# A change to a kernel

A Trainium2 kernel in raw Bass. Each change is traced through the code before it is run; then its result is given, and at the end why.

## The inputs

From the reference program:

~~~python
D_MODEL = 1024
BATCH = 1
SEQ = 512
DEPTH = 2
GRID_W = 64
CTX_LEN = 256
EPS = 1e-6
ROPE_THETA = 10000.0
Q_BLOCK = 128
MIX_HALF = D_MODEL // 2
HEAD_DIM = 64
GQA_Q_HEADS = MIX_HALF // HEAD_DIM
GQA_KV_HEADS = GQA_Q_HEADS // 4
GQA_IN = (GQA_Q_HEADS + 2 * GQA_KV_HEADS) * HEAD_DIM
HG_DK = 128
HG_DV = 128
HG_HEADS = MIX_HALF // HG_DV
HG_W = HG_HEADS * HG_DK
HG_IN = 5 * HG_W
GLA_CHUNK = 64
MLA_HEADS = MIX_HALF // HEAD_DIM
MLA_NOPE = 64
MLA_ROPE = 32
MLA_V = 64
MLA_Q_RANK = 384
MLA_KV_RANK = 256
MLA_IN = MLA_Q_RANK + MLA_KV_RANK + MLA_ROPE
S5_WIDTH = MIX_HALF
S5_GROUP = 16
S5_GROUPS = S5_WIDTH // S5_GROUP
S5_STATE = 64
EVEN_IN = GQA_IN + HG_IN
ODD_IN = MLA_IN + S5_WIDTH
MIX_OUT = 2 * MIX_HALF
PEER_HEADS = 8
PEER_KEYS = 128
N_EXPERTS = PEER_KEYS * PEER_KEYS
PEER_TOPK = 16
PEER_QDIM = 256
PEER_HALF = PEER_QDIM // 2
PEER_BLOCK = 128
N_EVEN = (DEPTH + 1) // 2
N_ODD = DEPTH // 2
kernel_name = 'hybrid_gqa_hgrn2_mla_s5_peer_dit'
~~~

The reference program's inputs, by name, type and shape:

~~~text
x: float32 [1, 512, 1024]
c: float32 [1, 1024]
ctx: float32 [1, 256, 1024]
c_ctx: float32 [1024]
ada_w: float32 [2, 1024, 6144]
ada_b: float32 [2, 6144]
norm1_g: float32 [2, 1024]
norm2_g: float32 [2, 1024]
ev_w_in: float32 [1, 1024, 3328]
ev_w_out: float32 [1, 1024, 1024]
gqa_qn_g: float32 [1, 64]
gqa_kn_g: float32 [1, 64]
hg_lb_logits: float32 [2, 2, 512]
hg_onorm_g: float32 [1, 128]
od_w_in: float32 [1, 1024, 1184]
od_w_out: float32 [1, 1024, 1024]
mla_qa_g: float32 [1, 384]
mla_w_qup: float32 [1, 384, 768]
mla_kva_g: float32 [1, 256]
mla_w_kvup: float32 [1, 256, 1024]
s5_a_re: float32 [1, 2, 32, 64]
s5_a_im: float32 [1, 2, 32, 64]
s5_log_dt: float32 [1, 2, 32]
s5_b_re: float32 [1, 2, 32, 64, 16]
s5_b_im: float32 [1, 2, 32, 64, 16]
s5_c_re: float32 [1, 2, 32, 16, 64]
s5_c_im: float32 [1, 2, 32, 16, 64]
s5_d: float32 [1, 512]
s5_w_glu: float32 [1, 512, 512]
s5_b_glu: float32 [1, 512]
peer_wq: float32 [2, 1024, 2048]
peer_keys: float32 [2, 8, 2, 128, 128]
peer_u: float32 [2, 16384, 1024]
peer_v: float32 [2, 16384, 1024]
final_g: float32 [1024]
~~~

## The kernel

This version passes the check below. Parts that the changes do not touch are left out, as marked.

~~~python
from contextlib import ExitStack
import numpy as np
import concourse.bass as bass
from concourse import mybir
F32 = mybir.dt.float32
F32R = mybir.dt.float32r
U32 = mybir.dt.uint32
ACT = mybir.ActivationFunctionType
ALU = mybir.AluOpType
AX = mybir.AxisListType
P = 128
D = 1024
# ... lines 13 to 27 left out
PEER_H, KEYS, TOPK, QDIM = 8, 128, 16, 256
SLOTS = PEER_H * TOPK
EXPERTS = KEYS * KEYS
# ... lines 31 to 40 left out
class Steps:
    def __init__(self, engine, sem):
        self.engine, self.sem, self.n = engine, sem, 0
    def __call__(self, instruction):
        instruction.then_inc(self.sem, 1)
        self.n += 1
    def settle(self):
        self.engine.wait_ge(self.sem, self.n)
class Arena:
# ... lines 50 to 59 left out
    def sem(self, *names):
        if not self.sems:
            Arena.stages += 1
            self.stack.callback(self.clear)
        base = FIRST_SEM + (Arena.stages % 2) * SEM_BANK
        for name in names:
            assert len(self.sems) < SEM_BANK
            self.sems.append(self.nc.alloc_semaphore(Arena.fresh(name), num=base + len(self.sems)))
        got = self.sems[-len(names):]
        return got[0] if len(got) == 1 else got
    def clear(self):
        base = FIRST_SEM + (Arena.stages % 2) * SEM_BANK
        self.nc.gpsimd.sem_clear(range(base, base + len(self.sems)))
        for sem in self.sems:
            self.nc.release_semaphore(sem)
    def block(self):
        return self.stack.enter_context(self.nc.Block())
class ModPiece:
    def __init__(self, a, g, units, ring, sums, turned, width=BANK, rows=None):
        self.g, self.units, self.ring, self.sums, self.at = g, units, ring, sums, turned
        self.width, self.tiles = width, width // P
        self.n, self.slots = len(units), min(len(ring), len(units))
        self.rows = a.sb("mod_rows", [P, 2, width]) if rows is None else rows
        self.loaded = [a.sem(f"mod_loaded{r}") for r in range(self.slots)]
        self.cleared, self.summed, self.row_ready, self.turned, self.scaled = a.sem(
            "mod_cleared", "mod_summed", "mod_row_ready", "mod_turned", "mod_scaled")
    def load(self, engine, j):
        if j >= self.slots:
            engine.wait_ge(self.summed, j - self.slots + 1)
        layer, u = self.units[j]
        src = self.g.d["ada_w"][layer].rearrange("(k p) n -> p k n", p=P)
        engine.dma_start(self.ring[j % self.slots][:], src[:, :, u * self.width:(u + 1) * self.width])\
            .then_inc(self.loaded[j % self.slots], 16)
    def clear(self, nc, dve):
        nc.vector.memset(self.g.ps[:, self.sums:self.sums + self.width], 0.0).then_inc(self.cleared, 1)
    def products(self, nc, pe, j):
        pe.wait_ge(self.loaded[j % self.slots], 16 * (j // self.slots + 1))
# ... lines 97 to 100 left out
        for k in range(DK):
            rows = slice(32 * (k % 4), 32 * (k % 4) + 2)
            last = nc.tensor.matmul(self.g.ps[rows, self.sums:self.sums + self.width], self.g.cond[:, k],
                                    self.ring[j % self.slots][:, k], start=(k < 4), stop=(k >= 4))
        last.then_inc(self.summed, 1)
    def keep_row(self, nc, act, j):
        act.wait_ge(self.summed, j + 1)
        if j >= 2:
            act.wait_ge(self.turned, j - 1)
        nc.scalar.copy(self.rows[:, j % 2], self.g.ps[:, self.sums:self.sums + self.width])\
            .then_inc(self.row_ready, 1)
    def to_channels(self, nc, pe, j):
# ... lines 113 to 117 left out
        last.then_inc(self.turned, 1)
    def keep(self, nc, dve):
        g, n = self.g, self.tiles
        own = Steps(dve, self.scaled)
        dve.wait_ge(self.turned, self.n)
        for j, (layer, u) in enumerate(self.units):
            own(nc.vector.tensor_tensor(
                g.mod[:, layer, n * u:n * u + n, :],
                g.ps[:, self.at + 2 * n * j:self.at + 2 * n * j + 2 * n].rearrange("p (m s) -> p m s", s=2),
                g.ada_b[:, 48 * layer + n * u:48 * layer + n * u + n].unsqueeze(2).to_broadcast([P, n, 2]), ALU.add))
        own.settle()
        for layer, u in self.units:
            end = n * (u + 1)
            if end not in (16, 40):
                continue
            which, norm, part = (0, "norm1", 1) if end == 16 else (1, "norm2", 4)
            at = VEC[norm][0] + 8 * layer
            gs = g.gs[:, layer, which]
            own(nc.vector.tensor_scalar(gs, g.mod[:, layer, 8 * part:8 * part + 8, :], 1.0, None, ALU.add))
            own.settle()
            own(nc.vector.tensor_tensor(gs, gs, g.vec[:, at:at + 8].unsqueeze(2).to_broadcast([P, 8, 2]), ALU.mult))
            own.settle()
def stage_load_tokens(nc, g):
    with ExitStack() as stack:
# ... lines 142 to 145 left out
        const_loaded, rows_loaded = a.sem("const_loaded", "rows_loaded")
        tile_loaded = [a.sem(f"tile_loaded{j}") for j in range(T // P)]
        transposed, evacuated_v, evacuated_s = a.sem("transposed", "evacuated_v", "evacuated_s")
        rows_turned, vec_ready, cond_ready, pick_ready = a.sem(
# ... lines 150 to 188 left out
        def _(dve):
# ... lines 190 to 203 left out
            mod.keep(nc, dve)
        @block.scalar
        def _(act):
# ... lines 207 to 224 left out
            for j in range(T // P):
                act.wait_ge(transposed, j + 1)
                src = ps[:, (j % 2) * 1024 + 512:(j % 2) * 1024 + 1024].rearrange("p (k t) -> p k t", t=P)
                nc.scalar.copy(g.x_t[:, 4:8, j * P:(j + 1) * P], src).then_inc(evacuated_s, 1)
# ... lines 229 to 235 left out
def stage_norm(nc, g, layer, which, t0, hi, lo, room, w_view, blocks, latents_first=False, later=None):
# ... lines 237 to 245 left out
    with ExitStack() as stack:
# ... lines 247 to 250 left out
        turned = sq[:, 1].rearrange("p (m t) -> p m t", t=P)
        squared, added, summed, root_in, rooted, turn_in, spread = a.sem(
            "squared", "added", "summed", "root_in", "rooted", "turn_in", "spread")
        scaled, hi_ready, w_loaded = a.sem("scaled", "hi_ready", "w_loaded")
        own_v = a.sem("own_v")
# ... lines 256 to 270 left out
        def _(act):
# ... lines 272 to 275 left out
            for k in range(DK):
                for i, (s, b, e) in enumerate(streams):
                    act.wait_ge(scaled, len(streams) * k + i + 1)
                    nc.scalar.activation(hi[:, k, cols(b, e)], x_n[:, k % 2, cols(b, e)], ACT.Identity,
                                         bias=g.mod[:, layer, shift + k, s:s + 1]).then_inc(hi_ready, 1)
# ... lines 281 to 283 left out
        def _(pe):
# ... lines 285 to 290 left out
            for b, e in halves(n):
                last = nc.tensor.matmul(ps[:, SPREAD + b:SPREAD + e], g.ones_d[:],
                                        turned[:, b // P:e // P].rearrange("p m t -> p (m t)"), start=True, stop=True)
# ... lines 294 to 301 left out
        def _(dve):
# ... lines 303 to 317 left out
            nc.vector.tensor_tensor(turned, g.ident[:].unsqueeze(1).to_broadcast([P, tiles, P]),
                                    rstd[:].unsqueeze(2).to_broadcast([P, tiles, P]), ALU.mult).then_inc(turn_in, 1)
            dve.wait_ge(spread, 1)
            def scale(k):
# ... lines 322 to 333 left out
            scale(0)
            for k in range(DK):
                if k + 1 < DK:
                    if k:
                        own.settle()
                    scale(k + 1)
                dve.wait_ge(scaled, len(streams) * (k + 1))
                remainder(k)
            if mod:
                mod.keep(nc, dve)
# ... lines 344 to 348 left out
def stage_project_split(nc, g, name, h_hi, h_lo, w_view, blocks, room, kc=DK):
    RING, SLOTS_PS = W_RING, 4
    widest = max(cols for _, cols, _ in blocks)
    units = [(b, kind, place, out) for b, (_, _, us) in enumerate(blocks) for kind, place, out in us]
    with ExitStack() as stack:
# ... lines 354 to 357 left out
        w_loaded = [a.sem(f"w_loaded{r}") for r in range(RING)]
        w_used, hi_ready, lo_ready, summed, kept_v, kept_s = a.sem("w_used", "hi_ready", "lo_ready", "summed",
# ... lines 360 to 370 left out
        def _(pe):
            for u, (b, kind, place, _) in enumerate(units):
# ... lines 373 to 377 left out
                for k in range(kc):
                    for i, (w, h) in enumerate(((w_hi, h_hi), (w_hi, h_lo), (w_lo, h_hi))):
                        start, stop = k == 0 and i == 0, k == kc - 1 and i == 2
                        if kind != "tokens":
                            m = min(P, cols - place)
                            t0 = CTX if kind == "latents" else 0
# ... lines 384 to 393 left out
        def result(u):
            b, kind, place, _ = units[u]
            at = (u % SLOTS_PS) * 2 * BANK
            cols = blocks[b][1]
            if kind != "tokens":
                return ps[0:min(P, cols - place), at:at + h_hi.shape[2] - (CTX if kind == "latents" else 0)]
# ... lines 400 to 420 left out
        def _(act):
            def hi(b):
# ... lines 423 to 425 left out
                nc.scalar.copy(of_block(w_hi, b), of_block(w_raw, b)).then_inc(hi_ready, 1)
            for b in range(min(RING, len(blocks))):
                hi(b)
            for u in range(len(units)):
                if u % 2:
                    act.wait_ge(summed, u + 1)
                    nc.scalar.copy(units[u][3], result(u)).then_inc(kept_s, 1)
# ... lines 433 to 436 left out
def column_blocks(c0, units):
    return [(c0 + P * m, 2 * P, [(kind, place - P * m, out) for kind, place, out in units[m:m + 2]])
# ... lines 439 to 441 left out
def stage_gqa_heads(nc, g, proj, q_t, k_t, spare, later):
    NT, NH, N = T // P, GQA_Q + GQA_KV, (GQA_Q + GQA_KV) * HEAD
    with ExitStack() as stack:
# ... lines 445 to 451 left out
        loaded, root_in, rooted, ready, transposed, kept, own_v = a.sem(
            "loaded", "root_in", "rooted", "ready", "transposed", "kept", "own_v")
# ... lines 454 to 457 left out
        def _(sp):
            sp.dma_start(gain[:, 0, :], g.d["gqa_qn_g"].to_broadcast([P, HEAD])).then_inc(loaded, 16)
            sp.dma_start(gain[:, 1, :], g.d["gqa_kn_g"].to_broadcast([P, HEAD])).then_inc(loaded, 16)
# ... lines 461 to 464 left out
        def _(dve):
# ... lines 466 to 477 left out
            for t in range(NT):
                own(nc.vector.tensor_tensor(sq[:, t].rearrange("p (h c) -> p h c", c=HEAD),
                                            proj[:, t, 0:N].rearrange("p (h c) -> p h c", c=HEAD),
                                            rstd[:, t].unsqueeze(2).to_broadcast([P, NH, HEAD]), ALU.mult))
            dve.wait_ge(loaded, 48)
            own.settle()
            for which, h0, nh in ((0, 0, GQA_Q), (1, GQA_Q, GQA_KV)):
                cols = slice(h0 * HEAD, (h0 + nh) * HEAD)
                for out, lo, hi in ((heads, 0, 2), (sq, 2, NT)):
                    for t in range(lo, hi):
                        own(nc.vector.tensor_tensor(out[:, t, cols].rearrange("p (h c) -> p h c", c=HEAD),
                                                    sq[:, t, cols].rearrange("p (h c) -> p h c", c=HEAD),
                                                    gain[:, which, :].unsqueeze(1).to_broadcast([P, nh, HEAD]),
# ... lines 491 to 493 left out
            for t in range(2, NT):
                for axis in range(2):
                    def half(x, i):
                        return x[:, t].rearrange("p (h a i c) -> p h a i c", a=2, i=2, c=16)[:, :, axis, i, :]
                    cos, sin = (rope[:, w, t - 2, axis, :].unsqueeze(1).to_broadcast([P, NH, 16]) for w in range(2))
# ... lines 499 to 511 left out
            mod.keep(nc, dve)
        @block.tensor
        def _(pe):
            for t in range(NT):
# ... lines 516 to 520 left out
                if t >= 3:
                    pe.wait_ge(kept, t - 2)
# ... lines 523 to 532 left out
        def _(act):
            act.wait_ge(root_in, 1)
            nc.scalar.activation(rstd[:], rstd[:], ACT.Sqrt).then_inc(rooted, 1)
            for t in range(NT):
# ... lines 537 to 540 left out
                nc.scalar.copy(q_t[:, :, t * P:(t + 1) * P],
                               ps[:, at:at + 4 * P].rearrange("p (j t) -> p j t", t=P))
                nc.scalar.copy(k_t[:, t * P:(t + 1) * P], ps[:, at + 4 * P:at + 5 * P]).then_inc(kept, 1)
            for j in range(NT // 2, mod.n):
                mod.keep_row(nc, act, j)
def stage_attention(nc, g, units):
    widest = max(u[1].shape[1] for u in units)
    with ExitStack() as stack:
# ... lines 549 to 554 left out
        scores_ready, max_ready, exps_ready, probs_ready, transposed, probs_t_ready, mixed, out_kept, own_v = a.sem(
# ... lines 556 to 640 left out
        def _(act):
            def exps(u):
# ... lines 643 to 648 left out
                nc.scalar.activation(probs[:, u % 4, 0:n], scores_at(u, 0, n), ACT.Exp,
                                     bias=neg_max[:, u % 2], accum_out=sums[:, u % 2]).then_inc(exps_ready, 1)
            def keep_turned(u):
# ... lines 652 to 655 left out
                nc.scalar.copy(probs_t[:, u % 4, 0:n], ps[:, TURN:TURN + n]).then_inc(probs_t_ready, 1)
# ... lines 657 to 664 left out
def build(nc, d, out, until=99, keep=None):
# ... lines 666 to 671 left out
    g.keep = keep
# ... lines 673 to 694 left out
def stage_hgrn2_gates(nc, g, hg, forget, keep_k, cum, spare, later):
    N = HG_HEADS * T
    with ExitStack() as stack:
        a = Arena(nc, stack)
        lb = a.sb("lb", [P, 5, 2, HG_HEADS])
        gate_ready, sig_ready, f_ready, log_ready, lb_in, lb_exp, own_v, cum_done = a.sem(
# ... lines 701 to 705 left out
        at = VEC["lb"][0]
# ... lines 707 to 733 left out
        def _(dve):
# ... lines 735 to 775 left out
            mod.keep(nc, dve)
def stage_hgrn2_scan(nc, g, hg, hg_v, keep_k, cum, y_t):
# ... lines 778 to 780 left out
    with ExitStack() as stack:
# ... lines 782 to 794 left out
        (mask_loaded, expo_in, expo_out, z_ready, multiplied, k_turned, k_tok_ready, gram_ready, pairs_ready,
         out_ready, out_kept, update_ready, state_ready, own_v) = a.sem(
            "mask_loaded", "expo_in", "expo_out", "z_ready", "multiplied", "k_turned", "k_tok_ready", "gram_ready",
# ... lines 798 to 802 left out
        def sides(m, x, d):
            v = x.rearrange("p (b i t) -> p b i t", i=2, t=m)
            r = v[:, :, 0, m - 1:m] if d == 0 else v[:, :, 1, 0:1]
            return v[:, :, 1 - d, :], v[:, :, d, :], r.to_broadcast([P, T // (2 * m), m])
# ... lines 807 to 814 left out
        def _(act):
# ... lines 816 to 822 left out
            for u, (d, h) in enumerate(units):
                act.wait_ge(k_turned, u + 1)
                nc.scalar.copy(k_tok[:], ps[:, TURN:TURN + T]).then_inc(k_tok_ready, 1)
                for i, c in enumerate(orders[d]):
                    if u + 1 < len(units):
                        exponentials(u + 1, shares[i])
                    if d == 0:
                        act.wait_ge(out_ready, u * NC + i + 1)
                        nc.scalar.copy(y_t[:, 4 + h, c * P:(c + 1) * P], ps[:, OUT:OUT + P]).then_inc(out_kept, 1)
        @block.gpsimd
        def _(pool):
            for u, (d, h) in enumerate(units):
# ... lines 835 to 837 left out
                for e in range(E):
                    x = expo[:, e % 2]
                    pool.wait_ge(expo_out, u * E + e + 1)
                    if e < len(HG_LEVELS):
                        m = HG_LEVELS[e]
                        nc.gpsimd.tensor_tensor(sides(m, z_of[u % 2][:, e], d)[1], sides(m, x, d)[1],
                                                sides(m, k, d)[1], ALU.mult).then_inc(multiplied, 1)
                    elif e == len(HG_LEVELS):
                        nc.gpsimd.tensor_tensor(q_dec_of[u % 2], x, q, ALU.mult).then_inc(multiplied, 1)
                    else:
                        if u:
                            pool.wait_ge(k_turned, u)
                        nc.gpsimd.tensor_tensor(k_dec[:], x, k, ALU.mult).then_inc(multiplied, 1)
        @block.vector
        def _(dve):
            own = Steps(dve, own_v)
            def prepare(u, steps):
# ... lines 855 to 859 left out
                def differences(e):
                    if u or e >= 2:
                        own.settle()
                        dve.wait_ge(multiplied, u * E + e - 1 if e else u * E)
# ... lines 864 to 872 left out
                    else:
                        nc.vector.tensor_tensor(x.rearrange("p (n t) -> p n t", t=P), last_of.to_broadcast([P, NC, P]),
# ... lines 875 to 879 left out
                for e in steps:
# ... lines 881 to 891 left out
                    elif e == len(HG_LEVELS):
                        own(nc.vector.tensor_copy(last_dec.unsqueeze(2),
# ... lines 894 to 927 left out
        def _(pe):
            for u, (d, h) in enumerate(units):
                unit = d * 4 + h
                z, q_dec = z_of[u % 2], q_dec_of[u % 2]
                pe.wait_ge(multiplied, (u + 1) * E)
# ... lines 933 to 972 left out
def stage_hgrn2_readout(nc, g, hg, y_t, w, w_rows):
    with ExitStack() as stack:
# ... lines 975 to 979 left out
        turned = sq[:].rearrange("p h (m t) -> p h m t", t=P)
        squared, summed, root_in, rooted, turn_in, spread, silu_ready, normed, w_loaded, own_v = a.sem(
# ... lines 982 to 999 left out
        def _(pe):
# ... lines 1001 to 1007 left out
            for h in range(HG_HEADS):
                pe.wait_ge(turn_in, h + 1)
                for lo, hi in halves(T):
                    last = nc.tensor.matmul(ps[:, h * 1024 + lo:h * 1024 + hi], g.ones_d[:],
                                            turned[:, h, lo // P:hi // P].rearrange("p m t -> p (m t)"),
# ... lines 1013 to 1015 left out
        def _(dve):
# ... lines 1017 to 1025 left out
            for h in range(HG_HEADS):
                nc.vector.tensor_tensor(turned[:, h], g.ident[:].unsqueeze(1).to_broadcast([P, NT, P]),
                                        rstd[:, h].unsqueeze(2).to_broadcast([P, NT, P]), ALU.mult).then_inc(turn_in, 1)
# ... lines 1029 to 1042 left out
def stage_mix_out(nc, g, layer, y_t, t0, w):
    n = T - t0
    with ExitStack() as stack:
# ... lines 1046 to 1050 left out
        y_hi_ready, y_lo_ready, w_hi_ready, w_lo_ready, summed, kept = a.sem(
            "y_hi_ready", "y_lo_ready", "w_hi_ready", "w_lo_ready", "summed", "kept")
# ... lines 1053 to 1057 left out
        def _(pe):
            for m in range(DK):
                pe.wait_ge(w_lo_ready, m + 1)
                if m >= 4:
                    pe.wait_ge(kept, m - 3)
# ... lines 1063 to 1072 left out
        def _(act):
            def round_w(m):
                if m >= 2:
                    act.wait_ge(summed, m - 1)
                nc.scalar.copy(w_hi[:, m % 2], block_of(m)).then_inc(w_hi_ready, 1)
            round_w(0)
            for k in range(DK):
                nc.scalar.copy(y_hi[:, k], y_t[:, k]).then_inc(y_hi_ready, 1)
# ... lines 1081 to 1083 left out
        def _(dve):
# ... lines 1085 to 1094 left out
            for m in range(DK):
# ... lines 1096 to 1106 left out
                last.then_inc(kept, 1)
def stage_scores(nc, g, layer, q_t, scores_d, x_d, n):
    NT, G2 = n // P, 2 * PEER_H
    with ExitStack() as stack:
# ... lines 1111 to 1114 left out
        loaded, keys_turned, keys_ready, scored, score_ready = a.sem(
            "loaded", "keys_turned", "keys_ready", "scored", "score_ready")
        stored = [a.sem(f"stored{b}") for b in range(2)]
        x_stored = a.sem("x_stored")
# ... lines 1119 to 1146 left out
        def _(act):
            act.wait_ge(keys_turned, 1)
            nc.scalar.copy(keys_t[:], ps[:, 0:4 * BANK].rearrange("p (g n) -> p g n", n=P)).then_inc(keys_ready, 1)
            for t in range(NT):
# ... lines 1151 to 1154 left out
                nc.scalar.copy(score[:, t % 2], ps[:, at:at + 4 * BANK].rearrange("p (g n) -> p g n", n=P))\
                    .then_inc(score_ready, 1)
TB, QUAD, HOTS, GROUP = 32, 4, 4, 4
U_RING, V_RING, V_ROWS = 8, 16, 8
ROUTE_STEPS = 31
class Turns:
    def __init__(self, n, dense):
# ... lines 1162 to 1166 left out
        self.quads = dense * P // QUAD
        self.tile_us = 1.25 + 8 * dense * P * 0.0017 + 1.2 * self.quads / KEYS
# ... lines 1169 to 1172 left out
        steps += [(self.normal_row(self.order.index(d)), 1, "slots", d) for d in range(dense)]
        steps += [(self.quad_row(q), 2, "quad", q) for q in range(self.quads)]
        self.events, self.at = {}, {}
        for row, _, kind, i in sorted(steps):
            self.events.setdefault(min(self.expert_tile(row) + 1, KEYS), []).append((kind, i))
            if kind != "second":
                self.at[kind, i] = len(self.at)
# ... lines 1180 to 1183 left out
    def quad_row(self, q):
        ready = self.normal_row(self.order.index(q // (P // QUAD))) + 8
        return max(int(self.first + self.step * q), ready + q % (P // QUAD) // 2)
# ... lines 1187 to 1193 left out
def stage_peer_activate(nc, g, layer, hi, lo, scores_d, acts_d, table, plan, expert, weight):
    NT, G2, ND, NG = plan.tiles, 2 * PEER_H, plan.dense * P, plan.fetched
    rows_of_u = g.d["peer_u"].rearrange("l e d -> (l e) d")
    u_rows = g.d["peer_u"][layer].rearrange("(a b) d -> a b d", b=KEYS)
    HALF = DK // 2
    with ExitStack() as stack:
        a = Arena(nc, stack)
        room = g.x_t[:].rearrange("p k t -> p (k t)")
        score = room[:, 0:2048].rearrange("p (g n) -> p g n", n=P)
        rest = room[:, 2048:4096].rearrange("p (g n) -> p g n", n=P)
        cand = room[:, 4096:6144].rearrange("p (h c) -> p h c", h=PEER_H)
        cand_rest = room[:, 2048:4096].rearrange("p (h c) -> p h c", h=PEER_H)
        hot = room[:, 4096:6144].rearrange("p (s a) -> p s a", a=TOPK)
        best = a.sb("best", [P, G2, TOPK])
        best_at = a.sb("best_at", [P, G2, TOPK], U32)
        best_key = a.sb("best_key", [P, G2, TOPK])
        top = a.sb("top", [P, PEER_H, TOPK])
        top_at = a.sb("top_at", [P, PEER_H, TOPK], U32)
        pick = best_at[:].rearrange("p (i h) k -> p i (h k)", i=2)
        pick_f = best[:].rearrange("p (i h) k -> p i (h k)", i=2)
        found = a.sb("found", [P, 2, SLOTS])
        gate = a.sb("gate", [P, 2 + NG, PEER_H, TOPK])
        gate_sum = a.sb("gate_sum", [P, PEER_H, 1])
        slots = a.sb("slots", [P, 3, ND])
        iota = a.sb("iota", [P, P])
        ident_r = a.sb("ident_r", [P, P], F32R)
        first_hot = a.sb("first_hot", [P, HOTS, QUAD, P])
        gate_hot = a.sb("gate_hot", [P, HOTS, QUAD, P])
        part = a.sb("part", [P, 2, P, TB])
        ring = a.sb("rows", [P, U_RING, D])
        h = a.sb("h_dense", [P, DK, ND])
        u_raw = a.sb("u_raw", [P, 2, D])
        u_t = a.sb("u_t", [P, 2, D])
        acts = a.sb("acts", [P, 2, ND])
        (loaded, ident_ready, score_loaded, score_used, routed, soft_in, soft_out, slots_ready, h_turned, consumed,
# ... lines 1229 to 1236 stand in the diff
        for r in range(U_RING):
            g.fetch_rounds[r] += plan.rows // U_RING
        block = a.block()
        ps = g.ps
        TURN, ACTS, GATE, H = 0, 2 * BANK, 4 * BANK, 6 * BANK
        def gate_of(t):
            return t % 2 if t < plan.dense else 2 + t - plan.dense
        def gate_bank(event):
            at = GATE + plan.at[event] % 2 * BANK
            return ps[:, at:at + BANK]
        def due(i):
            return plan.events.get(i, [])
        @block.sync
        def _(sp):
            def load(i):
                if i >= 2:
                    sp.wait_ge(turned, 2 * (i - 2) + 2)
                sp.dma_start(u_raw[:, i % 2:i % 2 + 1], u_rows[:, i:i + 1, :]).then_inc(u_loaded[i % 2], 16)
            def store(i):
                sp.wait_ge(gelued, i + 1)
                sp.dma_start(acts_d[i], acts[:, i % 2]).then_inc(acts_stored[i % 2], 16)
            def store_parts(events):
                for kind, q in events:
                    if kind == "quad" and q % (TB // QUAD) == TB // QUAD - 1:
                        at = q // (TB // QUAD)
                        sp.wait_ge(kept, plan.at[kind, q] + 1)
                        sp.dma_start(table[:, at], part[:, at % 2]).then_inc(part_stored[at % 2], 16)
# ... lines 1264 to 1267 left out
            sp.dma_start(iota[:], g.d["k_iota"]).then_inc(loaded, 16)
            for i in range(KEYS):
                if i + 2 < KEYS:
# ... lines 1271 to 1279 left out
                if i:
                    store_parts(due(i - 1))
            store(KEYS - 1)
            store_parts(due(KEYS - 1) + due(KEYS))
            for r in range(2):
                sp.wait_ge(acts_stored[r], 16 * KEYS // 2)
# ... lines 1286 to 1301 left out
        def _(pe):
            def turn(i, half):
                if half == 0:
                    pe.wait_ge(u_loaded[i % 2], 16 * (i // 2 + 1))
                if i:
                    pe.wait_ge(ut_ready, 2 * i + half - 1)
# ... lines 1308 to 1310 left out
                last.then_inc(turned, 1)
            def products(i, half):
                pe.wait_ge(ut_ready, 2 * i + half + 1)
                if half == 0 and i >= 2:
                    pe.wait_ge(gelued, i - 1)
                out = ps[:, ACTS + i % 2 * BANK:ACTS + i % 2 * BANK + ND]
                for k in range(half * HALF, (half + 1) * HALF):
                    last = nc.tensor.matmul(out, u_t[:, i % 2, k * P:(k + 1) * P], h[:, k], start=(k == 0),
                                            stop=(k == DK - 1))
                if half:
                    last.then_inc(acted, 1)
            def turn_h(j):
                if j:
                    pe.wait_ge(consumed, j * SLOTS)
                t = plan.dense + j
                for k in range(DK):
                    out = ps[:, H + k * P:H + (k + 1) * P]
                    nc.tensor.matmul(out, hi[:, k, t * P:(t + 1) * P], ident_r[:], start=True, stop=False)
                    last = nc.tensor.matmul(out, lo[:, k, t * P:(t + 1) * P], ident_r[:], start=False, stop=True)
                last.then_inc(h_turned, 1)
            def gates(events):
                for event in events:
                    kind, q = event
                    if kind == "second":
                        turn_h(q)
                        continue
                    out = gate_bank(event)
                    if plan.at[event] >= 2:
                        pe.wait_ge(kept, plan.at[event] - 1)
                    if kind == "slots":
                        pe.wait_ge(slots_ready, q + 1)
                        for c, what in enumerate((found[:, 0], found[:, 1],
                                                  gate[:, gate_of(q)].rearrange("p h k -> p (h k)"))):
# ... lines 1344 to 1349 stand in the diff
                    last.then_inc(multiplied, 1)
            pe.wait_ge(ident_ready, 1)
            turn_h(0)
            turn(0, 0)
            turn(0, 1)
            pe.wait_ge(h_ready, 1)
            for i in range(KEYS):
                if i + 1 < KEYS:
                    turn(i + 1, 0)
                products(i, 0)
                gates(due(i))
                if i + 1 < KEYS:
                    turn(i + 1, 1)
                products(i, 1)
            gates(due(KEYS))
        @block.scalar
        def _(act):
            def turned_out(i, half):
                act.wait_ge(turned, 2 * i + half + 1)
                if i >= 2:
                    act.wait_ge(acted, i - 1)
                c = half * HALF * P
                nc.scalar.copy(u_t[:, i % 2, c:c + BANK], ps[:, TURN + c:TURN + c + BANK]).then_inc(ut_ready, 1)
            def gelu(i):
                act.wait_ge(acted, i + 1)
                if i >= 2:
                    act.wait_ge(acts_stored[i % 2], 16 * (i // 2))
                at = ACTS + i % 2 * BANK
                nc.scalar.activation(acts[:, i % 2], ps[:, at:at + ND], ACT.Gelu).then_inc(gelued, 1)
            def keep(events):
                for event in events:
                    kind, q = event
                    if kind == "second":
                        continue
# ... lines 1384 to 1402 stand in the diff
            for i in range(KEYS):
                if i:
                    gelu(i - 1)
                if i + 1 < KEYS:
                    turned_out(i + 1, 0)
# ... lines 1408 to 1419 stand in the diff
        def _(dve):
            own = Steps(dve, own_v)
            def first_eight(values, without, out, at, groups):
                own.settle()
                for i in groups:
                    own(nc.vector.match_replace(without[:, i], out[:, i, 0:8], values[:, i], LOWEST))
                    own(nc.vector.max_index(at[:, i, 0:8], out[:, i, 0:8], values[:, i]))
            def maxima(values, out, k, groups):
                own.settle()
                for i in groups:
                    own(nc.vector.max(out[:, i, k:k + 8], values[:, i]))
            def indices(values, out, at, groups):
                own.settle()
                for i in groups:
                    own(nc.vector.max_index(at[:, i, 8:16], out[:, i, 8:16], values[:, i]))
            def lookup(i, step):
                own.settle()
                if step == 0:
                    own(nc.vector.tensor_tensor(hot, pick_f[:, i].unsqueeze(2).to_broadcast([P, SLOTS, TOPK]),
                                                iota[:, 0:TOPK].unsqueeze(1).to_broadcast([P, SLOTS, TOPK]),
                                                ALU.is_equal))
                elif step == 1:
                    h4 = hot.rearrange("p (h k) a -> p h k a", h=PEER_H)
                    keys_of = best_key[:].rearrange("p (h s) k -> p h s k", s=2)
                    own(nc.vector.tensor_tensor(h4, h4, keys_of[:, :, i, :].unsqueeze(2)
                                                .to_broadcast([P, PEER_H, TOPK, TOPK]), ALU.mult))
                else:
                    own(nc.vector.tensor_reduce(found[:, i], hot, AX.X, ALU.add))
            def route(rank, step):
# ... lines 1449 to 1461 left out
                elif step == 16:
# ... lines 1463 to 1466 left out
                    own(nc.vector.tensor_tensor(cand.rearrange("p h (a b) -> p h a b", a=TOPK),
                                                sides[:, :, 0, :].unsqueeze(3).to_broadcast([P, PEER_H, TOPK, TOPK]),
                                                sides[:, :, 1, :].unsqueeze(2).to_broadcast([P, PEER_H, TOPK, TOPK]),
# ... lines 1470 to 1476 left out
                elif step < 25:
                    indices(cand_rest, top, top_at, half)
                    if step == 24:
                        own.settle()
                        nc.vector.tensor_tensor(gate[:, gate_of(t)], top[:], top[:, :, 0:1].to_broadcast([P, PEER_H, TOPK]),
# ... lines 1482 to 1489 left out
                elif step < 28:
                    before = [d for d in plan.order[:rank] if d < plan.dense]
                    if step == 27 and before:
                        dve.wait_ge(multiplied, plan.at["slots", before[-1]] + 1)
                    lookup(0, step - 25)
                    if step == 27:
                        lookup(1, 0)
                elif step < 30:
                    lookup(1, step - 27)
                elif t >= plan.dense:
                    own.settle()
                    own(nc.vector.tensor_scalar(found[:, 0], found[:, 0], float(KEYS), float(layer * EXPERTS),
                                                ALU.mult, ALU.add))
                    own.settle()
                    own(nc.vector.tensor_tensor(found[:, 0], found[:, 0], found[:, 1], ALU.add))
                    own.settle()
                    nc.vector.tensor_copy(expert[:, t - plan.dense], found[:, 0]).then_inc(routed, 1)
            def normalise(rank):
                t = plan.order[rank]
                dve.wait_ge(soft_out, rank + 1)
                own(nc.vector.tensor_reduce(gate_sum[:], gate[:, gate_of(t)], AX.X, ALU.add))
                own.settle()
                own(nc.vector.reciprocal(gate_sum[:], gate_sum[:]))
                own.settle()
                own(nc.vector.tensor_tensor(gate[:, gate_of(t)], gate[:, gate_of(t)], gate_sum[:].to_broadcast([P, PEER_H, TOPK]),
                                            ALU.mult))
                if t < plan.dense:
                    own.settle()
                    dve.sem_inc(slots_ready, 1)
            def one_hots(q):
                b = q % HOTS
                if q % (P // QUAD) == 0:
                    dve.wait_ge(kept, plan.at["slots", q // (P // QUAD)] + 1)
# ... lines 1523 to 1531 stand in the diff
                last.then_inc(hot_ready, 1)
            nc.vector.tensor_tensor(h[:], hi[:, :, 0:ND].bitcast(F32), lo[:, :, 0:ND].bitcast(F32), ALU.add)\
                .then_inc(h_ready, 1)
            dve.wait_ge(loaded, 16)
            for step in range(ROUTE_STEPS):
                route(0, step)
            q = 0
            for s in range(plan.end):
                if s < plan.rows:
                    j = s // SLOTS
                    if s % SLOTS == 0:
                        dve.wait_ge(h_turned, j + 1)
                    row = ring[:, s % U_RING, :]
                    dve.wait_ge(fetched[s % U_RING], 16 * (rounds[s % U_RING] + s // U_RING + 1))
                    nc.vector.tensor_tensor_reduce(
                        out=row, in0=row, in1=ps[:, H:H + D], scale=1.0, scalar=0.0, op0=ALU.mult, op1=ALU.add,
                        accum_out=weight[:, j, s % SLOTS:s % SLOTS + 1]).then_inc(consumed, 1)
                if s == 10:
                    normalise(0)
                rank, step = s // 32 + 1, s % 32
                if rank < NT and step < ROUTE_STEPS:
                    route(rank, step)
                for past in range(1, NT):
                    if s == plan.normal_row(past):
                        normalise(past)
                while q < plan.quads and plan.quad_row(q) <= s:
                    one_hots(q)
                    q += 1
# ... lines 1560 to 1564 left out
def stage_peer_mix(nc, g, layer, acts_d, table, x_d, plan, expert, weight, spans):
    ND, NG = plan.dense * P, plan.fetched
    GROUPS, BANKS, PER = KEYS // GROUP, 4, plan.rows // (KEYS // GROUP)
    RESIDENT = ND * DK <= BANKS * BANK
    rows_of_v = g.d["peer_v"].rearrange("l e d -> (l e) d")
    v_rows = g.d["peer_v"][layer].rearrange("(a b) d -> a b d", b=KEYS)
    with ExitStack() as stack:
# ... lines 1572 to 1577 left out
        weighted, y_done, y_added, x_loaded, consumed, half_kept, summed, y_turned, added = a.sem(
            "weighted", "y_done", "y_added", "x_loaded", "consumed", "half_kept", "summed", "y_turned", "added")
        v_loaded, acts_loaded = ([a.sem(f"{name}{r}") for r in range(V_ROWS)] for name in ("v_loaded", "acts_loaded"))
        gates_loaded = [a.sem(f"gates_loaded{q}") for q in range(2)]
# ... lines 1582 to 1598 left out
        def _(sp):
            for j in range(KEYS):
# ... lines 1601 to 1622 left out
        def _(act):
            for t in range(NG):
                act.wait_ge(consumed, (t + 1) * SLOTS)
                nc.scalar.copy(y_tok[:, t], acc(0)).then_inc(half_kept, 1)
        @block.tensor
        def _(pe):
# ... lines 1629 to 1634 left out
            for i in range(GROUPS):
                if RESIDENT:
                    for j in range(i * GROUP, (i + 1) * GROUP):
                        ready(j)
                        for m in range(DK):
                            last = product(j, m, j == 0 and m * ND % BANK == 0,
                                           j == KEYS - 1 and (m + 1) * ND % BANK == 0)
# ... lines 1642 to 1722 left out
def stage_rms_channels(nc, g, x, kc, gain, factor=1.0):
    n = x.shape[2]
    with ExitStack() as stack:
# ... lines 1726 to 1729 left out
        turned = a.sb("rstd_diagonal", [P, tiles, P])
        squared, summed, root_in, rooted, turn_in, spread, own_v = a.sem(
# ... lines 1732 to 1742 left out
        def _(pe):
# ... lines 1744 to 1751 left out
            for lo, hi in halves(n):
                last = nc.tensor.matmul(ps[:, SPREAD + lo:SPREAD + hi], g.ones_d[:],
                                        turned[:, lo // P:hi // P].rearrange("p m t -> p (m t)"),
# ... lines 1755 to 1757 left out
        def _(dve):
# ... lines 1759 to 1770 left out
            nc.vector.tensor_tensor(turned[:], g.ident[:].unsqueeze(1).to_broadcast([P, tiles, P]),
                                    rstd[:].unsqueeze(2).to_broadcast([P, tiles, P]), ALU.mult).then_inc(turn_in, 1)
# ... lines 1773 to 1776 left out
def stage_mla_heads(nc, g, q_a, kv_a, k_rope, q_t, k_t, v_tok):
    QH, KH = MLA_NOPE + MLA_ROPE, MLA_NOPE + MLA_V
    NQ, NK = MLA_QR // P, MLA_KVR // P
    with ExitStack() as stack:
# ... lines 1781 to 1789 left out
        loaded, product, kept, kept_v, swapped, swap_free, k_ready, own_v = a.sem(
            "loaded", "product", "kept", "kept_v", "swapped", "swap_free", "k_ready", "own_v")
# ... lines 1792 to 1815 left out
        def _(pe):
            pe.wait_ge(loaded, 64)
            for u, (heads, m, n, _) in enumerate(units):
                at = (u % 3) * 1024
                if u >= 3:
                    pe.wait_ge(kept, u - 2)
# ... lines 1822 to 1830 left out
            pe.wait_ge(kept, len(units))
# ... lines 1832 to 1839 left out
        def _(act):
            for u, (heads, m, n, outs) in enumerate(units):
                act.wait_ge(product, u + 1)
                for c, out in enumerate(outs):
                    if c % 2 == 0:
                        last = nc.scalar.copy(out, ps[c * m:(c + 1) * m, (u % 3) * 1024:(u % 3) * 1024 + n])
                last.then_inc(kept, 1)
            act.wait_ge(k_ready, 1)
            for h in range(MLA_H):
                nc.scalar.copy(k_t[64:96, h, :], k_turned[:])
        @block.vector
        def _(dve):
# ... lines 1852 to 1861 left out
            dve.wait_ge(kept, len(units))
# ... lines 1863 to 1880 left out
def stage_s5_parameters(nc, g, rate, turns, b_t, c_t):
    N = 2 * S5_TILES
    with ExitStack() as stack:
# ... lines 1884 to 1895 left out
        loaded, spread, turned, par_ready, trig_in, trig_out, own_v, pad_ready, pad_turned, pad_kept = a.sem(
            "loaded", "spread", "turned", "par_ready", "trig_in", "trig_out", "own_v", "pad_ready", "pad_turned",
# ... lines 1898 to 1921 left out
        def _(pe):
            pe.wait_ge(spread, 1)
            nc.tensor.transpose(ps[:, 0:3 * N], rows[:], g.ident[:3 * N, :3 * N]).then_inc(turned, 1)
# ... lines 1925 to 1933 left out
        def _(act):
# ... lines 1935 to 1938 left out
            nc.scalar.activation(f[:, 4], turns[:], ACT.Sin, scale=TWO_PI).then_inc(trig_out, 1)
            nc.scalar.activation(f[:, 5], turns[:], ACT.Sin, scale=TWO_PI / 2).then_inc(trig_out, 1)
            for n, (m, part, d, j) in enumerate(jobs):
# ... lines 1942 to 1944 left out
                if m == "b":
                    nc.scalar.copy(b_t[:, part, tiles, :], src).then_inc(pad_kept, 1)
                elif part == 0:
                    nc.scalar.copy(c_t[:, 0, tiles, :], src)
# ... lines 1949 to 1952 left out
        def _(dve):
            own = Steps(dve, own_v)
            dve.wait_ge(loaded, n_loads)
            nc.vector.tensor_copy(rows[2 * N:3 * N, :].rearrange("r (g p) -> r g p", g=2),
                                  dt_rows[2 * N:3 * N, :].unsqueeze(2).to_broadcast([N, 2, S5_P])).then_inc(spread, 1)
            dve.wait_ge(turned, 1)
# ... lines 1959 to 1998 left out
            re = f[:, 9].unsqueeze(2).to_broadcast([P, N, S5_C])
            im = f[:, 11].unsqueeze(2).to_broadcast([P, N, S5_C])
# ... lines 2001 to 2006 left out
            for n, (m, part, d, j) in enumerate(jobs):
                if n >= 2:
                    dve.wait_ge(pad_turned, n - 1)
                if m == "b":
                    tiles = slice(d * S5_TILES + 4 * j, d * S5_TILES + 4 * j + 4)
                    last = tt(padded[:, n % 2].rearrange("p i (g c) -> p i g c", g=8),
                              b_eff[:, part, tiles].unsqueeze(2).to_broadcast([P, 4, 8, S5_C]),
                              b_mask[:].unsqueeze(3).to_broadcast([P, 4, 8, S5_C]), ALU.mult)
                else:
                    last = tt(padded[:, n % 2].rearrange("p i (g s) -> p (i g) s", g=2),
                              c_nat[:, part, d * 4 + j].unsqueeze(1).to_broadcast([P, 8, S5_P]),
                              c_mask[:].unsqueeze(2).to_broadcast([P, 8, S5_P]), ALU.mult)
                last.then_inc(pad_ready, 1)
def stage_s5_scan(nc, g, u_t, rate, turns, b_t, c_t, z_t, later):
    units = [(j, i, d) for j in range(4) for i in range(4) for d in range(2)]
    with ExitStack() as stack:
# ... lines 2023 to 2033 left out
        (loaded, rounding_ready, phase_made, phase_rounded, phase_ready, half_ready, sq_ready, trig_ready, bu_ready, bu_used, scanned, prods_ready, y_ready,
         y_read, own_v, phase_used, d_added) = a.sem(
# ... lines 2036 to 2080 left out
        def _(act):
            def phases(n):
# ... lines 2083 to 2088 left out
                nc.scalar.activation(phase[:, n % 2], tau[:, d], ACT.Copy, scale=turns[:, unit:unit + 1])\
                    .then_inc(phase_made, 1)
                act.wait_ge(phase_made, n + 1)
                nc.scalar.activation(whole[:], phase[:, n % 2], ACT.Identity, bias=to_whole[:])\
# ... lines 2093 to 2096 left out
            for n in range(len(units)):
# ... lines 2098 to 2103 left out
                nc.scalar.activation(sin[:, b], phase[:, b], ACT.Sin, scale=-TWO_PI)
                nc.scalar.activation(cos[:, b], phase[:, b], ACT.Sin, scale=TWO_PI / 2).then_inc(half_ready, 1)
# ... lines 2106 to 2108 left out
                nc.scalar.activation(cos[:, b], cos[:, b], ACT.Identity, bias=1.0, scale=-2.0)\
# ... lines 2110 to 2117 left out
        def _(dve):
# ... lines 2119 to 2135 left out
            for n, (j, i, d) in enumerate(units):
# ... lines 2137 to 2155 left out
                for part in range(2):
                    x, out = v[:, part], s[:, b, part]
                    if d == 0:
                        own(nc.vector.tensor_tensor_scan(out, r.to_broadcast([P, T]), x, 0.0, ALU.mult, ALU.add))
                    else:
                        own(nc.vector.tensor_tensor_scan(out[:, 0:CTX][:, ::-1], r.to_broadcast([P, CTX]),
                                                         x[:, 0:CTX][:, ::-1], 0.0, ALU.mult, ALU.add))
                if d == 1:
                    own.settle()
                    for part in range(2):
                        x, out = v[:, part], s[:, b, part]
                        own(nc.vector.tensor_tensor_scan(out[:, CTX:T][:, ::-1], r.to_broadcast([P, LAT]),
# ... lines 2168 to 2173 left out
            mod.keep(nc, dve)
# ... lines 2175 to 2185 left out
def stage_s5_glu(nc, g, z_t, w_out, w_rows):
    with ExitStack() as stack:
# ... lines 2188 to 2190 left out
        loaded, w_loaded, summed, gated = a.sem("loaded", "w_loaded", "summed", "gated")
# ... lines 2192 to 2207 left out
        def _(act):
            for m in range(4):
                act.wait_ge(summed, m + 1)
                at = VEC["s5_bglu"][0] + m
                nc.scalar.activation(gate[:, m], ps[:, m * BANK:(m + 1) * BANK], ACT.Sigmoid,
                                     bias=g.vec[:, at:at + 1]).then_inc(gated, 1)
# ... lines 2214 to 2219 left out
def stage_output(nc, g):
    x = g.x_t[:, :, CTX:T]
    at = VEC["final"][0]
    stage_rms_channels(nc, g, x, DK, g.vec[:, at:at + 8])
    with ExitStack() as stack:
        a = Arena(nc, stack)
        rows = a.sb("out_rows", [P, LAT // P, D])
        turned, kept, stored = a.sem("turned", "kept", "stored")
# ... lines 2228 to 2230 left out
        def _(pe):
            for t in range(LAT // P):
# ... lines 2233 to 2235 left out
                last.then_inc(turned, 1)
        @block.vector
        def _(dve):
            for t in range(LAT // P):
                dve.wait_ge(turned, t + 1)
                nc.vector.tensor_copy(rows[:, t], ps[:, t * 1024:(t + 1) * 1024]).then_inc(kept, 1)
        @block.sync
        def _(sp):
            for t in range(LAT // P):
                sp.wait_ge(kept, t + 1)
                sp.dma_start(g.out[0, t * P:(t + 1) * P, :], rows[:, t]).then_inc(stored, 16)
            sp.wait_ge(stored, 16 * (LAT // P))
def peer(nc, g, layer, t0, until=99):
    n = T - t0
    spans = [(0, LAT, CTX, 0)] + ([(LAT, T, 0, 1)] if t0 == 0 else [])
    with ExitStack() as stack:
        a = Arena(nc, stack)
        plan = Turns(n, DENSE_TILES[layer])
        nd = plan.dense * P
        scores_d = nc.dram_tensor(f"scores{layer}", (n // P, P, 2 * PEER_H, KEYS), F32).ap()
        acts_d = nc.dram_tensor(f"activations{layer}", (KEYS, P, nd), F32).ap()
        table = nc.dram_tensor(f"gate_table{layer}", (P, nd // TB, KEYS, TB), F32).ap()
# ... lines 2258 to 2440 left out
def kernel(**inputs):
# ... lines 2442 to 2446 left out
    d = {name: nc.dram_tensor(name, v.shape, mybir.dt.from_np(v.dtype), kind="ExternalInput").ap()
         for name, v in arrays.items()}
    out = nc.dram_tensor("out", (1, LAT, D), F32, kind="ExternalOutput").ap()
# ... lines 2450 to 2452 left out
~~~

## The check

Each version is built for the chip and then run in the instruction-level simulator with its race detector on. The run must end, and the outputs must be finite and agree with the reference within bounds. A version can fail by a data race, a semaphore race, a deadlock, NaN or inf, wrong values, a read of memory that it has not written, or a refusal by the build. The simulator fills memory that was never written with NaN and refuses most reads of bytes that still belong to an earlier tile.

## Change 1, to the kernel above

~~~diff
--- before.py
+++ after.py
@@ -1229,8 +1229,9 @@
          gelued_rows, weighed, own_v) = a.sem(
             "loaded", "ident_ready", "score_loaded", "score_used", "routed", "soft_in", "soft_out", "slots_ready",
             "h_turned", "consumed", "gelued_rows", "weighed", "own_v")
-        h_ready, turned, ut_ready, acted, gelued, hot_ready, multiplied, kept = a.sem(
-            "h_ready", "turned", "ut_ready", "acted", "gelued", "hot_ready", "multiplied", "kept")
+        h_ready, turned, ut_ready, acted, gelued, hot_ready, multiplied, kept, first_ready, own_a = a.sem(
+            "h_ready", "turned", "ut_ready", "acted", "gelued", "hot_ready", "multiplied", "kept", "first_ready",
+            "own_a")
         u_loaded, acts_stored, part_stored = ([a.sem(f"{name}{r}") for r in range(2)]
                                               for name in ("u_loaded", "acts_stored", "part_stored"))
         fetched, rounds = g.fetched, list(g.fetch_rounds)
@@ -1344,6 +1345,7 @@
                             last = nc.tensor.transpose(out[:, c * P:(c + 1) * P], what, g.ident[:])
                     else:
                         pe.wait_ge(hot_ready, q + 1)
+                        pe.wait_ge(first_ready, q + 1)
                         for j in range(QUAD):
                             last = nc.tensor.matmul(out[:, j * P:(j + 1) * P], first_hot[:, q % HOTS, j],
                                                     gate_hot[:, q % HOTS, j], start=True, stop=True)
@@ -1384,19 +1386,36 @@
                     act.wait_ge(multiplied, plan.at[event] + 1)
                     bank = gate_bank(event)
                     if kind == "slots":
-                        nc.scalar.copy(slots[:, :, q * P:(q + 1) * P],
-                                       bank[:, 0:3 * P].rearrange("p (c t) -> p c t", t=P)).then_inc(kept, 1)
+                        nc.scalar.activation(slots[:, 0, q * P:(q + 1) * P], bank[:, 0:P], ACT.Copy, scale=-1.0)
+                        nc.scalar.copy(slots[:, 1:3, q * P:(q + 1) * P],
+                                       bank[:, P:3 * P].rearrange("p (c t) -> p c t", t=P)).then_inc(kept, 1)
                     else:
                         at, t = divmod(q * QUAD, TB)
                         if t == 0 and at >= 2:
                             act.wait_ge(part_stored[at % 2], 16 * (at // 2))
                         nc.scalar.copy(part[:, at % 2, :, t:t + QUAD], bank.rearrange("p (t m) -> p m t", m=P))\
                             .then_inc(kept, 1)
+            def first_hots(events):
+                for kind, q in events:
+                    if kind == "quad":
+                        b, c = q % HOTS, q * QUAD
+                        if q % (P // QUAD) == 0:
+                            act.wait_ge(kept, plan.at["slots", q // (P // QUAD)] + 1)
+                        if q >= HOTS:
+                            act.wait_ge(multiplied, plan.at["quad", q - HOTS] + 1)
+                        for j in range(QUAD):
+                            last = nc.scalar.activation(first_hot[:, b, j], iota[:], ACT.Abs,
+                                                        bias=slots[:, 0, c + j:c + j + 1])
+                        last.then_inc(own_a, 1)
+                        act.wait_ge(own_a, q + 1)
+                        nc.scalar.activation(first_hot[:, b], first_hot[:, b], ACT.Relu, bias=iota[:, 1:2],
+                                             scale=-1.0).then_inc(first_ready, 1)
             def soft(rank):
                 act.wait_ge(soft_in, rank + 1)
                 t = plan.order[rank]
                 nc.scalar.activation(gate[:, gate_of(t)], gate[:, gate_of(t)], ACT.Exp).then_inc(soft_out, 1)
             softs = {plan.expert_tile(plan.route_row(rank, 25)) + 2: rank for rank in range(1, NT)}
+            act.wait_ge(loaded, 16)
             nc.scalar.copy(ident_r[:], g.ident[:]).then_inc(ident_ready, 1)
             turned_out(0, 0)
             turned_out(0, 1)
@@ -1408,12 +1427,16 @@
                 keep(due(i))
                 if i + 1 < KEYS:
                     turned_out(i + 1, 1)
+                if i + 1 < KEYS:
+                    first_hots(due(i + 1))
                 if i == 8:
                     soft(0)
                 if i in softs:
                     soft(softs[i])
             gelu(KEYS - 1)
-            keep(due(KEYS))
+            for event in due(KEYS):
+                first_hots([event])
+                keep([event])
             act.wait_ge(consumed, plan.rows)
             nc.scalar.activation(weight, weight, ACT.Gelu).then_inc(gelued_rows, 1)
         @block.vector
@@ -1523,9 +1546,6 @@
                 if q >= HOTS:
                     dve.wait_ge(multiplied, plan.at["quad", q - HOTS] + 1)
                 c = q * QUAD
-                nc.vector.tensor_tensor(first_hot[:, b], iota[:].unsqueeze(1).to_broadcast([P, QUAD, P]),
-                                        slots[:, 0, c:c + QUAD].unsqueeze(2).to_broadcast([P, QUAD, P]),
-                                        ALU.is_equal)
                 for j in range(QUAD):
                     last = nc.vector.tensor_scalar(gate_hot[:, b, j], iota[:], slots[:, 1, c + j:c + j + 1],
                                                    slots[:, 2, c + j:c + j + 1], ALU.is_equal, ALU.mult)
~~~

### Trace

1. The diff in order.
- The semaphore list gains `first_ready` and `own_a`.
- PE gains `pe.wait_ge(first_ready, q + 1)` before the quad matmuls.
- `keep` on ACT splits the slots copy: plane 0 goes through `ACT.Copy` with scale -1.0, and planes 1 and 2 are copied with the increment of `kept`.
- `first_hots` is new on ACT. It writes `first_hot[:, b]` from `iota` and `slots[:, 0]`.
- ACT gains a wait on `loaded` at 16.
- In the tile loop, `first_hots(due(i + 1))` follows `turned_out(i + 1, 1)`. The tail alternates `first_hots([event])` and `keep([event])`.
- `one_hots` on DVE loses its `is_equal` write of `first_hot`.

2. Semaphores. The lists count 13 names, then 10 (8 before), then 3 × 2 = 6, which makes 29 instead of 27. The assert is `len(self.sems) < SEM_BANK`, and the value of `SEM_BANK` stands in left-out lines. The peer mix stage shows 9 + 16 + 2 = 27 before its own unseen lines. Nothing printed puts the limit below 29, so this remains a small risk.

3. Arithmetic. Does the ACT form give the same matrix? With slot key f, `slots[:, 0]` holds -f. Abs with bias -f gives |m - f|. Relu with scale -1.0 and bias `iota[:, 1:2]` gives max(0, 1 - |m - f|). `iota` is used elsewhere as 0..127 along the free dimension, with `iota[:, 0:TOPK]` compared against indices, so column 1 is 1.0 on each partition. For integer f the result is 1 at m = f and 0 elsewhere: f = 0, m = 0 gives 1; f = 0, m = 1 gives 0; f = 127, m = 127 gives 1. f is a sum of one-hot products of integer indices, so it is exact, and the removed `is_equal` also needed that. The Trainium skill's ScalarE page applies scale and bias as one fp32 FMA and lists abs and relu as cheap functions with a 1 ULP budget, in every set. The values agree.

4. Operands. The bias `slots[:, 0, c + j:c + j + 1]` is [P, 1] fp32 in SBUF, and so is `iota[:, 1:2]`. The Abs output is [P, 128]. Relu works in place on [P, 4, 128] with equal input and output patterns. The negating Copy reads 128 columns of a PSUM bank, which ScalarE may read, and writes SBUF. All are legal.

5. Is the negated plane complete before its reader? `nc.scalar.activation(slots[:, 0, ...])` carries no increment, and the next copy increments `kept`. The Trainium skill's PSUM page calls the ScalarE queue strict FIFO, with engine-attached updates firing on completion, so the later copy's increment covers the earlier one. `first_hots` waits for `plan.at["slots", q // 32] + 1` at q = 0, 32, 64. `kept` rises by one per non-"second" event, matching `plan.at`. The PSUM bank is also released only by that same increment. This closes. Other readers of plane 0 would see a sign change; the printed one was the removed DVE line, while PE and the DVE gate one-hot use planes 1 and 2 or `first_hot`.

6. RAW between Abs and Relu. Four Abs instructions run, the last increments `own_a`, and then `act.wait_ge(own_a, q + 1)` holds the queue. At q = 0 the value is 1, at q = 50 it is 51, and at the last quad it equals the quad count. Quads arrive in increasing order because `sorted(steps)` orders by row and then q. The wait is met exactly by the fourth Abs.

7. WAR on the four `first_hot` slots. At q = 4, b = 0, ACT waits `multiplied >= plan.at["quad", 0] + 1`. `multiplied` rises once per event in PE order, which is `plan.at` order, so the matmuls of quad 0 are done. PE reads quad q only after `first_ready >= q + 1`, whose increment sits on the Relu. For q < 4 the slots are fresh. DVE keeps its own `multiplied` wait for `gate_hot`, and its `last.then_inc(hot_ready, 1)` stays on the gate one-hot. The removed write took no wait with it.

8. `iota` on ACT: `act.wait_ge(loaded, 16)` comes before anything else, with the one printed DMA `sp.dma_start(iota[:], ...)` incrementing it. DVE uses the same threshold. ACT therefore starts later, but this DMA precedes the tile loop on SP and needs nothing from ACT in the printed lines.

9. Deadlock: could ACT in `first_hots(due(i + 1))` need its own later work? First case: the slots event and its first quad share a tile list. `quad_row` is at least `normal_row + 8`, while the slots row is `normal_row`. By the printed cost, 3 dense tiles give about 7.4 µs a tile. If 384 fetched rows spread over 128 tiles there are 3 rows a tile, so 8 rows are at least two tiles apart. `expert_tile` and the dense counts are left out, so this is a rough figure.

10. Second case: many quads in one list. With k quads in `due(i + 1)`, the last waits for list position k - 5. PE can multiply list positions 0 and 1 without any `keep` of that list, since `kept` is needed only from two events back. PE reaches `gates(due(i + 1))` after `products(i + 1, 0)`, which needs `ut_ready` 2i + 3 and `gelued` i. Both are given by ACT before `first_hots` at tile i, namely by `turned_out(i + 1, 0)` and `gelu(i - 1)`. `turn(i + 2, 0)` needs `ut_ready` 2i + 3 as well. So k up to 6 is safe. With 96 quads over most of 128 tiles, k is about 1; a catch-up burst of two per row at 3 rows gives 6. The margin holds under that estimate.

11. Third case: `soft` now follows `first_hots` in tile i. The wait inside is for quad q - 4, which at about one quad a tile belongs to an earlier list already kept by `keep(due(i))`. DVE then needs no new `soft_out`. The first route's `soft(0)` at i = 8 is the same: DVE blocks in `normalise(0)` at row 10, and no quad is due before its slots, which lie later.

12. The tail: `first_hots([event])` then `keep([event])`. For a quad, quad q - 4 has already been kept. For a slots event `first_hots` does nothing and `keep` stores it before the next quad. PE takes `gates(due(KEYS))` in the same order. Quads in `due(0)` would be skipped by `first_hots`, but events land in `expert_tile(row) + 1`, at least 1 for rows at tile 0 or later. Every quad is produced once.

13. Weighing. No data race or value fault appears. The riskiest new access is ACT's write of `first_hot[:, b]` over a slot PE may still be reading, and `act.wait_ge(multiplied, plan.at["quad", q - HOTS] + 1)` closes it. The remaining danger is a dense event list causing a hang, then the semaphore bank limit; both depend on unseen numbers, and the estimates favour the kernel. The forecast is that it passes.

Verdict before the run: it passes the check (chance of passing: 79 in 100).

### Result

The version passed the check. It also gave the right result on a Trainium2 chip.

## Why change 1 passed

A near version deadlocked:

~~~text
DeadlockException: Deadlock detected!
simulate(): machine quiescent with 27 timeline(s) still parked — deadlock:
  core 0 I-10594: parked on SemWait { wait: SyncWait { sync_type: semaphore, id: 173, ant_name: Some("consumed"), wait_mode: sem_ge_imm, wait_value: Some(375), wait_reg: None }, receive_overhead_ns: 8 }
  core 0 I-14111: parked on SemWait { wait: SyncWait { sync_type: semaphore, id: 184, ant_name: Some("kept_3"), wait_mode: sem_ge_imm, wait_value: Some(92), wait_reg: None }, receive_overhead_ns: 12 }
[cut]
~~~

From that version to this one:

~~~diff
--- before.py
+++ after.py
@@ -1428,5 +1428,6 @@
                 if i + 1 < KEYS:
                     turned_out(i + 1, 1)
-                first_hots(due(i + 1))
+                if i + 1 < KEYS:
+                    first_hots(due(i + 1))
                 if i == 8:
                     soft(0)
@@ -1434,5 +1435,7 @@
                     soft(softs[i])
             gelu(KEYS - 1)
-            keep(due(KEYS))
+            for event in due(KEYS):
+                first_hots([event])
+                keep([event])
             act.wait_ge(consumed, plan.rows)
             nc.scalar.activation(weight, weight, ACT.Gelu).then_inc(gelued_rows, 1)
~~~

The riskiest place is the last event list. `min(self.expert_tile(row) + 1, KEYS)` piles every late event into `due(KEYS)`. `first_hots` for a quad waits `act.wait_ge(multiplied, plan.at["quad", q - HOTS] + 1)`. PE, from the third event of a list on, needs `kept` from that same list (`pe.wait_ge(kept, plan.at[event] - 1)`). ACT issues both, so building a whole list before keeping any of it works for at most six quads: the seventh waits for the third's matmuls, and the third waits for the first's `keep`.

The passing tail runs `first_hots([event])` then `keep([event])`, so quad q - 4 is already kept. The guard `if i + 1 < KEYS` leaves `due(KEYS)` to that tail.

The near version ran `first_hots(due(KEYS))` whole at the last tile, before `keep(due(KEYS))`. Its message shows a wait for `kept_3` at 92. This is likely PE at the event with `plan.at` 93, third in the list, waiting for the keep of event 91. The wait on `consumed` at 375 is likely a row fetcher stalled behind DVE; its partner is cut. The deciding rule is from the code: ACT's queue is in order, and its later `keep` is what frees PE. The message confirms the stall.

The trace in hindsight. The forecast was right. Step 10 found the limit, "k up to 6 is safe", and recounting `HOTS` = 4 plus two gate banks gives the same six. Step 12 found the interleaved tail that removes the limit where it matters, though it did not say that the `min(..., KEYS)` clamp makes this list the long one. The semaphore count of 29 holds, and ids 173 and 184 fit the order of the names. Steps 2, 9 and 10 rested on left-out lines or estimates: `SEM_BANK`, `expert_tile` and the dense counts. The pass settles the bank doubt and shows that no earlier list stalls for this configuration.

To carry over. When one in-order engine is given both the filling of a small ring and the draining that frees its consumer, count how many items it fills before it drains, above all in the last list, where a clamp gathers late events.
